# A change to a kernel

A Trainium2 kernel in raw Bass for eight cores. Each change is traced through the code before it is run; then its result is given, and at the end why.

## The inputs

From the reference program:

~~~python
D_MODEL = 1024
BATCH = 8
SEQ = 2048
DEPTH = 1
DEC_BATCH = 128
DEC_SEQ = 8
PAST_LEN = 16384
PAGE_SIZE = 128
D_A = D_MODEL
D_B = D_MODEL
K_A = 3
K_B = 31
PLE_DIM = 256
EPS = 1e-6
LN_EPS = 1e-5
SPLITS = [D_A, 2 * D_A, 3 * D_A, 4 * D_A,
          4 * D_A + D_B, 4 * D_A + 2 * D_B, 4 * D_A + 3 * D_B,
          4 * D_A + 3 * D_B + D_MODEL]
D_IN = 4 * D_A + 3 * D_B + 2 * D_MODEL
kernel_name = "hybrid_shortconv_conformer_conv_decoder_step"
def setup_inputs(seed: int = 0) -> dict:
    key = jax.random.key(seed)
    ks = jax.random.split(key, 24)
    f32 = jnp.float32
    def nrm(k, shape, scale):
        return jax.random.normal(k, shape, f32) * scale
    return {
        "x_prompt": nrm(ks[0], (BATCH, SEQ, D_MODEL), 1.0),
        "x_sample": nrm(ks[1], (DEC_BATCH, DEC_SEQ, D_MODEL), 1.0),
        "state_conv_a": nrm(ks[2], (DEPTH, DEC_BATCH, K_A - 1, D_A), 1.0),
        "state_conv_b": nrm(ks[3], (DEPTH, DEC_BATCH, K_B - 1, D_B), 0.5),
        "p_prompt": nrm(ks[4], (DEPTH, BATCH, SEQ, PLE_DIM), 1.0),
        "p_sample": nrm(ks[5], (DEPTH, DEC_BATCH, DEC_SEQ, PLE_DIM), 1.0),
        "g_mix": 1.0 + nrm(ks[6], (DEPTH, D_MODEL), 0.02),
        "w_in": nrm(ks[7], (DEPTH, D_MODEL, D_IN), D_MODEL ** -0.5),
        "w_conv_a": nrm(ks[8], (DEPTH, K_A, D_A), K_A ** -0.5),
        "w_out_a": nrm(ks[9], (DEPTH, D_A, D_MODEL), D_A ** -0.5),
        "w_conv_b": nrm(ks[10], (DEPTH, K_B, D_B), K_B ** -0.5),
        "b_conv_b": nrm(ks[11], (DEPTH, D_B), 0.02),
        "ln_g": 1.0 + nrm(ks[12], (DEPTH, D_B), 0.02),
        "ln_b": nrm(ks[13], (DEPTH, D_B), 0.02),
        "w_out_b": nrm(ks[14], (DEPTH, D_B, D_MODEL), D_B ** -0.5),
        "w_o": nrm(ks[15], (DEPTH, D_MODEL, D_MODEL), D_MODEL ** -0.5),
        "w_pe": nrm(ks[16], (DEPTH, PLE_DIM, D_MODEL), PLE_DIM ** -0.5),
        "g_ple": 1.0 + nrm(ks[17], (DEPTH, D_MODEL), 0.02),
        "w_pg": nrm(ks[18], (DEPTH, D_MODEL, D_MODEL), D_MODEL ** -0.5),
        "g_final": 1.0 + nrm(ks[19], (D_MODEL,), 0.02),
    }
~~~

## The kernel

This version passes the check below. Parts that the changes do not touch are left out, as marked.

~~~python
import collections
import contextlib
import numpy as np
import concourse.bass as bass
import concourse.mybir as mybir
from concourse.bass_utils import run_bass_kernel_spmd
F32 = mybir.dt.float32
BF16 = mybir.dt.bfloat16
AF = mybir.ActivationFunctionType
ALU = mybir.AluOpType
D = 1024
NCH = 8
EPS = 1e-6
LN_EPS = 1e-5
NTOK = 2176
NP = 1024
NS = 128
TM = NP + NS
# ... lines 19 to 26 left out
BLOCKS = [
    dict(row0=0, t0=0, ns=0, nt=8, g0=0),
    dict(row0=1024, t0=1024, ns=NS, nt=9, g0=8),
]
def token_rows():
    rows = []
    for b in BLOCKS:
        for ph in range(NPH):
            rows += [b["t0"] + NPH * i + ph for i in range(NCOL)]
    rows += list(range(2048, NTOK))
    return np.array(rows)
# ... lines 38 to 54 left out
NU = len(UNITS) // len(BLOCKS)
# ... lines 56 to 74 left out
def pair_order(nt, ahead):
    o = [("A", 0), ("A", 1), ("T", 0)]
    for t in range(nt):
        o += [("pe", t)]
        if ahead and t + 3 == nt:
            o += [("A", nt - 1)]
        o += [("pg", t)]
        if t + 2 < nt and not (ahead and t + 3 == nt):
# ... lines 83 to 101 left out
def x_order():
    o = []
    for b, blk in enumerate(BLOCKS):
        o += [("next", n) for n in FIRST[b]]
        o.append(("own", blk["g0"]))
        for t in range(blk["nt"]):
            if t + 1 < blk["nt"] and not (b == 0 and t == 6):
                o.append(("own", blk["g0"] + t + 1))
# ... lines 110 to 116 left out
NX0 = BLOCKS[0]["nt"] + BLOCKS[1]["nt"]
def turn_counts():
    n, out = [0, 0, 0], {}
    for b, blk in enumerate(BLOCKS):
        for t in range(2, blk["nt"]):
            n[t % 3] += 1
            out[b, t] = n[t % 3]
    return out
TURNS = turn_counts()
def stores_before(b, t):
    return t // 3 + ([3, 3, 2][t % 3] if b == 1 else 0)
XBF = {(b, t): 8 * b + t + 1 for b in range(2) for t in range(8)}
def square_order():
    o = [("h", t) for t in range(8)]
    for b, blk in enumerate(BLOCKS):
        g0, nt = blk["g0"], blk["nt"]
        o += [("n", n) for n in FIRST[b]]
        if b == 0:
            for t in range(5):
                o += [("a", t), ("n", t + 2)] + ([("b", t - 1)] if t > 0 else [])
            o += [("a", 5), ("n", 7), ("b", 4), ("n", 8), ("a", 6), ("a", 7), ("b", 5), ("b", 6), ("b", 7)]
            continue
        for t in range(nt):
            o.append(("a", g0 + t))
# ... lines 141 to 147 stand in the diff
COUNTERS = (
# ... lines 149 to 158 stand in the diff
    + ["rr0", "rr1", "cw0", "cw1", "vh0", "vh1", "vk0", "vk1", "mr", "rs", "u2d0", "u2d1", "u2d2"]
    + ["und0", "und1", "yd0", "yd1", "yd2", "yh0", "yh1", "identf", "vecs", "hist", "hista", "sk", "gfin", "gmix", "pt"]
    + [f"wo{k}" for k in range(NCH)]
    + [f"wp{k}" for k in range(NCH)]
    + ["we0", "we1"]
)
Counters = collections.namedtuple("Counters", COUNTERS)
class Engine:
    def __init__(self, e):
        self.e = e
        self.passed = {}
    def wait_ge(self, sem, value):
        if self.passed.get(sem.name, 0) < value:
            self.e.wait_ge(sem, value)
            self.passed[sem.name] = value
def build_program():
    nc = bass.Bass("TRN2", target_bir_lowering=False)
# ... lines 176 to 179 left out
    x_d = din("x", [NTOK, D])
    pT_d = din("pT", [2, 128, NTOK])
# ... lines 182 to 192 left out
    gfin_d = din("gfin", [128, D])
    gmixb_d = din("gmixb", [128, D])
    ident_d = din("ident", [128, 128])
    y_d = dout("y", [NTOK, D])
# ... lines 197 to 199 left out
    with contextlib.ExitStack() as st:
        def sb(name, shape, dt):
            return st.enter_context(nc.sbuf_tensor("t_" + name, shape, dt))
        class Region:
# ... lines 204 to 206 left out
            def at(self, lo, n, dt):
                size = 4 if dt == F32 else 2
                return (self.f if dt == F32 else self.b)[:, lo // size:lo // size + n]
# ... lines 210 to 215 left out
        ssq = sb("ssq", [128, 64], F32)
        mhalf = sb("mhalf", [128, 1], F32)
        epsc = sb("epsc", [128, 1], F32)
        lnst = sb("lnst", [128, 48], F32)
        rsd = sb("rsd", [128, 64], F32)
# ... lines 221 to 226 left out
        YA = Region("ya", NCH * TM * 2)
        yaT = YA.b.rearrange("p (k n) -> p k n", k=NCH)
        gfin = YA.at(0, D, F32)
        gmixb = YA.at(4096, D, F32)
        pT = YA.at(8192, 2 * TM, BF16).rearrange("p (q n) -> p q n", q=2)
        CB = Region("c", NCH * TM * 4)
# ... lines 233 to 235 left out
        ybuf = [CB.at(o, D, F32) for o in (0, 4096, 12288)]
# ... lines 237 to 245 left out
        TA = Region("ta", 3 * TM * 4)
        tas = [TA.at(TM * 4 * i, TM, F32) for i in range(3)]
        u2T = [TA.at(2048 * i, D, BF16).rearrange("p (k t) -> p k t", k=NCH) for i in range(3)]
# ... lines 249 to 252 left out
        TP = Region("tmp", 6 * TM * 4)
# ... lines 254 to 257 left out
        Bbuf = [TP.at(TM * 4 * (3 + i), D, F32) for i in range(3)]
# ... lines 259 to 278 left out
        pair_out = dict(A=s.hres, T=s.u2c, pe=s.emul, pg=s.gtanh)
# ... lines 280 to 286 left out
        s_yd = [s.yd0, s.yd1, s.yd2]
        def vcol(off, j=0):
            return vecs[:, off + j:off + j + 1]
        def pf(b, kind, j, lo, hi):
            o = 512 * bank_of(b, kind, j)
            return psf[:, o + lo:o + hi]
# ... lines 293 to 317 left out
        def tensor_program(e):
# ... lines 319 to 345 left out
            def from_u(b, kind, j, ready=None):
# ... lines 347 to 349 left out
                for lo, hi in columns(0):
                    if b == 0:
                        pe.wait_ge(s.ut, 8)
                    else:
                        for n in range(lo // 128, hi // 128):
                            pe.wait_ge(s_und[n % 2], 16 * (n // 2 + 1))
                    for k in range(NCH):
                        if ready and lo == 512 and k == 3:
                            weights(t + 1)
                        if ready and lo == 512 and k == 5:
                            ready()
                        if ready and lo == 512 and k == 6:
                            slot_free(t + 1)
                        if b == 1 and lo == 512 and k == 7:
# ... lines 364 to 370 left out
                        i = mm(pf(b, kind, j, lo, hi), w[:, 128 * k:128 * k + 128], uT[:, k, lo:hi], k == 0, k == 7)
                i.then_inc(unit_done[kind], 1)
            def from_y(b, kind, j):
# ... lines 374 to 376 left out
                for k in range(NCH):
                    pe.wait_ge(s.ya if kind == "oa" else s.yb, 8 * b + k + 1)
                    src = yaT if kind == "oa" else ybT
                    for lo, hi in columns(b):
                        i = mm(pf(b, kind, j, lo, hi), w[:, 128 * k:128 * k + 128], src[:, k, lo:hi], k == 0, k == 7)
                i.then_inc(unit_done[kind], 1)
            def conv_ready(b, j):
# ... lines 384 to 386 left out
                else:
                    pe.wait_ge(s.vhist, j + 1)
# ... lines 389 to 394 left out
                else:
                    pe.wait_ge(s.gtanh, 8)
# ... lines 397 to 409 left out
            def head():
                pe.wait_ge(s.zero, 1)
# ... lines 412 to 424 left out
                def part(u, lo, hi):
                    b_, kind, j = UNITS[u]
                    bank = HEAD_BANK[kind, j][lo // 512]
                    w = weights(u)
                    pe.wait_ge(s.ut, hi // 128)
                    for k in range(NCH):
                        i = mm(ps[:, bank, lo % 512:lo % 512 + hi - lo], w[:, 128 * k:128 * k + 128], uT[:, k, lo:hi],
# ... lines 432 to 459 left out
            def pair_free(b, kind, t):
                before = pair_before(b, kind, t)
                if before is not None:
                    okind, ot = before
                    if okind == "T":
                        pe.wait_ge(s.u2c, 3 * b + 3)
                    else:
                        pe.wait_ge(pair_out[okind], BLOCKS[b]["g0"] + ot + 1)
# ... lines 468 to 489 left out
            def gate(b, t):
                pair_free(b, "pg", t)
                p = pair_of(b, "pg", t)
                if t == 1:
                    pe.wait_ge(s.u2c, 3 * b + 3)
# ... lines 495 to 499 left out
                for k, h in order:
                    if t == 0:
                        pe.wait_ge(s.u2c, 3 * b + 1 + k // 4)
                    pe.wait_ge(s.wscaled, 8 * b + k + 1)
                    i = mm(ps[:, p + h, :], u2T[t % 3][:, k, :], wpg_t[k][:, 512 * h:512 * h + 512], k == 0, k == 7)
# ... lines 505 to 508 left out
            def turn_tile(b, t):
                pe.wait_ge(s.xbf, XBF[b, t])
# ... lines 511 to 578 left out
        def scalar_program(e):
            ac = Engine(e)
            def square_rows(kind, i, src, col, n=D, dst=junk):
                ac.wait_ge(s.squared, SQPOS[kind, i])
                e.activation(out=dst[:, 0:n], in_=src, func=AF.Square, scale=0.0625 if kind == "a" else 0.03125,
                             accum_out=ssq[:, col:col + 1]).then_inc(s.squared, 1)
            def head_tanh(j, h):
# ... lines 586 to 589 left out
                e.activation(out=dst[:, 512 * h:512 * h + 512], in_=ps[:, bank, :], func=AF.Tanh,
                             scale=0.5).then_inc(s.e_bg, 1)
            def glu_tanh(b, j):
                c, T = 8 * b + j, NP + BLOCKS[b]["ns"]
                ac.wait_ge(s.bg, c + 3)
                if b == 1 and j == 0:
                    ac.wait_ge(s.eadd, 7)
                ac.wait_ge(s.e_bv, c + 2)
                e.activation(out=t_gate[:, 0:T], in_=pf(b, "bg", j, 0, T), func=AF.Tanh, scale=0.5).then_inc(s.e_bg, 1)
# ... lines 599 to 610 left out
            def sample_history(j):
# ... lines 612 to 614 left out
                e.activation(out=R[v][0:96, :].rearrange("p (g w) -> p g w", w=W)[:, :, 0:NSEQ],
                             in_=RS[v][0:96, :].rearrange("p (g n) -> p g n", n=NSEQ), func=AF.Copy,
                             scale=2.0).then_inc(s.vhist, 1)
            def square_conv(b, j):
# ... lines 619 to 630 left out
                else:
# ... lines 632 to 634 left out
                    if b == 1:
                        ac.wait_ge(s.yout, 8)
                e.activation(out=dst[:, 0:T], in_=cbuf[:, j, 0:T], func=AF.Square, bias=vcol(V_B2, j)).then_inc(s.csq, 1)
            def short_in(b, j):
# ... lines 639 to 642 left out
                if b == 1 and j == 0:
                    ac.wait_ge(s.eadd, 8)
# ... lines 645 to 671 left out
            def short_gate(b, j):
# ... lines 673 to 676 left out
                if b == 1 and j == 0:
                    ac.wait_ge(s.eadd, 7)
                e.activation(out=t_z[:, 0:T], in_=pf(b, "az", j, 0, T), func=AF.Silu).then_inc(s.e_az, 1)
            def merge_gate(b, kind, j):
# ... lines 681 to 698 left out
                e.activation(out=dst[:, 0:T], in_=pf(b, kind, j, 0, T), func=AF.Tanh, scale=0.5).then_inc(
# ... lines 700 to 710 left out
            def norm_silu(b, j):
                T, tx = NP + BLOCKS[b]["ns"], tmp[5 - j % 2]
                ac.wait_ge(s.nadd, 8 * b + j + 1)
                e.activation(out=tx[:, 0:T], in_=tx[:, 0:T], func=AF.Silu, scale=vcol(V_LNG, j),
                             bias=vcol(V_LNB, j)).then_inc(s.ynorm, 1)
            def scale_gate_rows(b, k):
                ac.wait_ge(s_wp[k], 16 * (b + 1))
                e.activation(out=wpg_t[k], in_=wpg_t[k], func=AF.Copy, scale=vcol(V_GPLE, k)).then_inc(s.wscaled, 1)
            def rows_bf16(b, t):
                g = BLOCKS[b]["g0"] + t
                ac.wait_ge(s.hres, g + 1)
                if t in (2, 3):
                    ac.wait_ge(s.turn, 2 * b + t - 1)
                elif t > 3:
                    ac.wait_ge(s_u2d[(t - 2) % 3], 16 * TURNS[b, t - 2])
                e.copy(out=xb[t % 2], in_=Abuf[t % 3]).then_inc(s.xbf, 1)
            def gate_tanh(b, t, h=None):
                g, p = BLOCKS[b]["g0"] + t, pair_of(b, "pg", t)
                lo, hi = (0, D) if h is None else (512 * h, 512 * h + 512)
                ac.wait_ge(s.gate, g + 1 + (h or 0))
                ac.wait_ge(s.ars, g + 1)
                if t >= 3:
                    ac.wait_ge(s.yout, g - 2)
                else:
                    ac.wait_ge(s.m, 8 * b + 8)
                e.activation(out=Bbuf[t % 3][:, lo:hi], in_=psf[:, 512 * p + lo:512 * p + hi], func=AF.Tanh,
                             scale=rsd[:, COL_A + g:COL_A + g + 1]).then_inc(s.gtanh, 1)
            def next_squares(n, ahead=False):
# ... lines 739 to 750 stand in the diff
            for t in range(8):
                ac.wait_ge(s_xh[t], 16)
                square_rows("h", t, cbuf[:, t, 0:D], COL_HEAD + t)
            head_tanh(0, 0)
            head_tanh(0, 1)
            head_tanh(1, 0)
            head_tanh(1, 1)
            for b, blk in enumerate(BLOCKS):
                nt, g0 = blk["nt"], blk["g0"]
                if b == 1:
                    glu_tanh(b, 0)
                    conv_halo(b, 0)
                    glu_tanh(b, 1)
                    conv_halo(b, 1)
                for j in range(NCH):
                    short_in(b, j)
                    if b == 0 and j < 2:
# ... lines 768 to 813 left out
                def row_squares(t):
                    ac.wait_ge(s.eadd, g0 + t + 1)
                    square_rows("b", g0 + t, Bbuf[t % 3], COL_B + g0 + t)
                def own_squares(t):
                    square_rows("a", g0 + t, Abuf[t % 3], COL_A + g0 + t)
# ... lines 819 to 833 left out
                    row_squares(4)
                    next_squares(8)
                    rows_bf16(b, 7)
                    gate_tanh(b, 5)
                    own_squares(6)
                    own_squares(7)
                    gate_tanh(b, 6)
                    row_squares(5)
                    gate_tanh(b, 7)
                    row_squares(6)
                    row_squares(7)
                    continue
                for t in range(nt):
                    if t > 0:
                        gate_tanh(b, t - 1)
                    if t + 1 == nt:
                        ac.wait_ge(s.hres, g0 + nt)
                    own_squares(t)
# ... lines 852 to 870 stand in the diff
                n = 2 * j + h + 1
                dv.wait_ge(s.bv, n)
                dv.wait_ge(s.e_bg, n)
                src = t_gate if j == 0 else t_sq
                lo, hi = 512 * h, 512 * h + 512
                e.scalar_tensor_tensor(out=vt[j][:, lo:hi], in0=src[:, lo:hi], scalar=1.0,
                                       in1=ps[:, HEAD_BANK["bv", j][h], :], op0=ALU.add, op1=ALU.mult).then_inc(s.e_bv, 1)
            def glu_value(b, j):
                c, v, T = 8 * b + j, j % 2, NP + BLOCKS[b]["ns"]
                dv.wait_ge(s.e_bg, c + 3)
                dv.wait_ge(s.bv, c + 3)
                dv.wait_ge(s.zv, c - 1)
                if b == 1 and j < 2:
                    dv.wait_ge(s.hres, 8)
                    dv.wait_ge(s.xnn, 9)
                val = pf(b, "bv", j, 0, NP)
                i = e.scalar_tensor_tensor(out=vt[v][:, :], in0=t_gate[:, 0:NP], scalar=1.0, in1=val[:, 0:NP],
                                           op0=ALU.add, op1=ALU.mult)
                if b == 1:
                    if j >= 2:
                        dv.wait_ge(s.vks, j - 1)
                        dv.wait_ge(s.stap, 8 * (j - 1))
                    e.scalar_tensor_tensor(
                        out=vkeep[v][:, 0:32].rearrange("p (h c) -> p h c", c=2),
                        in0=phases(t_gate[:, 0:NP])[:, :, 62:64], scalar=1.0, in1=phases(val[:, 0:NP])[:, :, 62:64],
                        op0=ALU.add, op1=ALU.mult)
                    i = e.scalar_tensor_tensor(out=vkeep[v][:, 32:160], in0=t_gate[:, NP:T], scalar=1.0,
                                               in1=sf("bv", j), op0=ALU.add, op1=ALU.mult)
# ... lines 899 to 918 left out
            def short_in(b, j):
# ... lines 920 to 926 left out
                i = e.tensor_tensor(out=F[:, 128:1152], in0=pf(b, "ac", j, 0, NP), in1=t_h[:, 0:NP], op=ALU.mult)
                if b == 1:
                    i = e.tensor_tensor(out=F[:, 1184:1312], in0=sf("ac", j), in1=t_h[:, NP:T], op=ALU.mult)
                i.then_inc(s.sext, 1)
            def short_gate(b, j):
# ... lines 932 to 934 left out
                i = e.tensor_tensor(out=t_z[:, 0:NP], in0=pf(b, "ab", j, 0, NP), in1=t_z[:, 0:NP], op=ALU.mult)
                if b == 1:
                    i = e.tensor_tensor(out=t_z[:, NP:T], in0=sf("ab", j), in1=t_z[:, NP:T], op=ALU.mult)
                i.then_inc(s.e_ab, 1)
            def taps(b, j, ks):
# ... lines 940 to 943 left out
                for k in ks:
# ... lines 945 to 950 left out
                    for lo, hi, o in parts:
                        src = F[:, o:o + hi - lo]
                        if k == 0:
                            i = e.tensor_scalar(out=t_tap[:, lo:hi], in0=src, scalar1=wt, scalar2=None, op0=ALU.mult)
                        else:
                            i = e.scalar_tensor_tensor(out=t_tap[:, lo:hi], in0=src, scalar=wt, in1=t_tap[:, lo:hi],
                                                       op0=ALU.mult, op1=ALU.add)
                    i.then_inc(s.tap, 1)
            def short_out(b, j):
# ... lines 960 to 964 left out
                e.tensor_tensor(out=yaT[:, j, 0:T], in0=t_tap[:, 0:T], in1=t_z[:, 0:T], op=ALU.mult).then_inc(s.ya, 1)
            def conv_out(b, j):
# ... lines 967 to 976 left out
                if b == 1:
                    if j > 0:
                        dv.wait_ge(s.csamp, j)
                    else:
                        dv.wait_ge(s.gate, 8)
                        dv.wait_ge(s.squared, SQPOS["b", 7] + 1)
# ... lines 983 to 985 left out
            def conv_turn(b, j):
                c = 8 * b + j
                dv.wait_ge(s.t1, c + 1)
                if b == 1:
                    dv.wait_ge(s.proj, 8)
                    for i in range(3):
                        dv.wait_ge(s_yd[i], 16 * stores_before(1, i))
                e.transpose(out=cbuf[:, j, 0:NP], in_=t_Z[:, 0:NP]).then_inc(s.t2, 1)
            def sample_conv_out(j):
# ... lines 995 to 997 left out
                dv.wait_ge(s.stap, 8 * j + 8)
                e.tensor_tensor(out=cbuf[:, j, NP:TM].rearrange("p (t q) -> p t q", t=8),
                                in0=Zs[:, 512:768].rearrange("p (t q) -> p t q", t=8)[:, :, 0:16],
                                in1=sacc[j % 2].rearrange("p (t q) -> p t q", t=8), op=ALU.add).then_inc(s.csamp, 1)
            def norm_squares(b, j):
# ... lines 1003 to 1005 left out
                e.tensor_tensor(out=accq[:, 0:T], in0=accq[:, 0:T], in1=t_sq[:, 0:T],
                                op=ALU.add).then_inc(s.csumsq, 1)
            def norm_sums(b, j):
# ... lines 1009 to 1012 left out
                if j == 0:
# ... lines 1014 to 1016 left out
                    e.tensor_scalar(out=accs[:, 0:T], in0=cbuf[:, 0, 0:T], scalar1=vcol(V_B2, 0), scalar2=None,
                                    op0=ALU.add).then_inc(s.csum, 1)
                else:
                    dv.wait_ge(s.csum, c)
                    e.scalar_tensor_tensor(out=accs[:, 0:T], in0=cbuf[:, j, 0:T], scalar=vcol(V_B2, j),
                                           in1=accs[:, 0:T], op0=ALU.add, op1=ALU.add).then_inc(s.csum, 1)
                    if (b, j) != (1, 7):
                        norm_squares(b, j)
            def norm_factors(b):
# ... lines 1026 to 1035 left out
                e.tensor_tensor(out=var, in0=mean, in1=mean, op=ALU.mult).then_inc(s.lnv, 1)
                dv.wait_ge(s.lnv, 6 * b + 2)
                e.scalar_tensor_tensor(out=var, in0=sqs.rearrange("p (c k) -> p c k", k=32)[:, :, 0],
                                       scalar=4.0 * LN_EPS, in1=var, op0=ALU.add, op1=ALU.subtract).then_inc(s.lnv, 1)
                dv.wait_ge(s.lnr, b + 1)
                e.tensor_copy(out=sqs.rearrange("p (c k) -> p c k", k=32),
                              in_=root.unsqueeze(2).to_broadcast([128, n, 32]))
                e.scalar_tensor_tensor(out=lnst[:, 32:32 + n], in0=mean, scalar=-1.0, in1=root, op0=ALU.mult,
                                       op1=ALU.mult).then_inc(s.lnv, 1)
# ... lines 1045 to 1050 left out
            def merged(b, kind, j):
                c, T = 8 * b + j, NP + BLOCKS[b]["ns"]
                if kind == "oa":
# ... lines 1054 to 1058 left out
                    e.scalar_tensor_tensor(out=tas[j % 3][:, 0:T], in0=g[:, 0:T], scalar=1.0, in1=pf(b, "oa", j, 0, T),
                                           op0=ALU.add, op1=ALU.mult).then_inc(s.e_oa, 1)
# ... lines 1061 to 1064 left out
                e.scalar_tensor_tensor(out=g[:, 0:T], in0=g[:, 0:T], scalar=1.0, in1=pf(b, "ob", j, 0, T),
                                       op0=ALU.add, op1=ALU.mult).then_inc(s.e_ob, 1)
                dv.wait_ge(s.e_ob, c + 1)
                dv.wait_ge(s.e_oa, c + 1)
                e.tensor_tensor(out=mT[:, j, 0:T], in0=tas[j % 3][:, 0:T], in1=g[:, 0:T],
                                op=ALU.add).then_inc(s.m, 1)
            def norm(b, j):
# ... lines 1072 to 1076 left out
                e.scalar_tensor_tensor(out=tx[:, 0:T], in0=cbuf[:, j, 0:T], scalar=vcol(V_B2, j), in1=accs[:, 0:T],
                                       op0=ALU.add, op1=ALU.mult).then_inc(s.nmul, 1)
                dv.wait_ge(s.nmul, c + 1)
                e.tensor_tensor(out=tx[:, 0:T], in0=tx[:, 0:T], in1=accq[:, 0:T], op=ALU.add).then_inc(s.nadd, 1)
            def norm_out(b, j):
                c, T, tx = 8 * b + j, NP + BLOCKS[b]["ns"], tmp[5 - j % 2]
                dv.wait_ge(s.ynorm, c + 1)
                dv.wait_ge(s.e_zb, c + 1)
                e.tensor_tensor(out=ybT[:, j, 0:T], in0=tx[:, 0:T], in1=tmp[1 + j % 3][:, 0:T],
                                op=ALU.mult).then_inc(s.yb, 1)
            def last_rows_bf16():
# ... lines 1088 to 1092 left out
                e.scalar_tensor_tensor(out=halves(xb[0]), in0=ps[:, p:p + 2, :], scalar=0.5, in1=halves(xs[k]),
                                       op0=ALU.mult, op1=ALU.add).then_inc(s.xlast, 1)
            def tile_turned(b, t):
                dv.wait_ge(s.turn, 2 * b + t + 1)
                src = psb[:, pair_of(b, "T", 0) + t, :].rearrange("p (k t) -> p k t", t=128)
                for ks in ((slice(0, 4), slice(4, 8)) if t == 0 else (slice(0, 8),)):
                    e.tensor_copy(out=u2T[t][:, ks, :], in_=src[:, ks, :]).then_inc(s.u2c, 1)
            def residual(b, t):
                g, p = BLOCKS[b]["g0"] + t, pair_of(b, "A", t)
# ... lines 1102 to 1104 left out
                if t >= 3:
                    dv.wait_ge(s.xbf, g - 2)
                    dv.wait_ge(s.squared, SQPOS["a", g - 3] + 1)
                    dv.wait_ge(s.eadd, g - 2)
                e.scalar_tensor_tensor(out=halves(Abuf[t % 3]), in0=ps[:, p:p + 2, :], scalar=0.5, in1=halves(xs[k]),
                                       op0=ALU.mult, op1=ALU.add).then_inc(s.hres, 1)
            def gated(b, t, h=None):
                g, p = BLOCKS[b]["g0"] + t, pair_of(b, "pe", t)
                B = Bbuf[t % 3]
                lo, hi = (0, D) if h is None else (512 * h, 512 * h + 512)
                dv.wait_ge(s.emb, g + 1)
                dv.wait_ge(s.gtanh, g + 1 + (h or 0))
                e.scalar_tensor_tensor(out=B[:, lo:hi], in0=B[:, lo:hi], scalar=1.0,
                                       in1=psf[:, 512 * p + lo:512 * p + hi], op0=ALU.add,
                                       op1=ALU.mult).then_inc(s.emul, 1)
            def embedded(b, t, h=None):
                g = BLOCKS[b]["g0"] + t
                A, B = Abuf[t % 3], Bbuf[t % 3]
                lo, hi = (0, D) if h is None else (512 * h, 512 * h + 512)
# ... lines 1124 to 1132 stand in the diff
                dv.wait_ge(s.brs, g + 1)
                dv.wait_ge(s.gfin, 16 * (b + 1))
                before = stores_before(b, t)
                if before > 0:
                    dv.wait_ge(s_yd[t % 3], 16 * before)
                if t < 3:
                    dv.wait_ge(s.ob, 8 * b + 8)
                e.scalar_tensor_tensor(out=ybuf[t % 3][:, lo:hi], in0=Bbuf[t % 3][:, lo:hi],
                                       scalar=rsd[:, COL_B + g:COL_B + g + 1], in1=gfin[:, lo:hi], op0=ALU.mult,
                                       op1=ALU.mult).then_inc(s.yout, 1)
            def next_rows(n):
                k, there = x_slot("next", n)
                dv.wait_ge(s.nrs, n + 1)
                dv.wait_ge(s.gmix, 16)
                dv.wait_ge(s_xs[k], there)
                if n >= 2:
                    dv.wait_ge(s_und[n % 2], 16 * (n // 2))
                else:
                    dv.wait_ge(s.nadd, 8)
                e.scalar_tensor_tensor(out=xn[n % 2], in0=xs[k], scalar=rsd[:, COL_N + n:COL_N + n + 1], in1=gmixb,
                                       op0=ALU.mult, op1=ALU.mult).then_inc(s.xnn, 1)
            e.memset(mhalf[:], -0.5)
            e.memset(epsc[:], EPS)
            e.memset(Zv[:, 0:512], 0.0).then_inc(s.zero, 1)
# ... lines 1157 to 1163 left out
            e.tensor_scalar(out=vecs[:, V_B2:V_B2 + 8], in0=vecs[:, V_B2:V_B2 + 8], scalar1=2.0, scalar2=None,
                            op0=ALU.mult).then_inc(s.init, 1)
            def head_scale(t):
                dv.wait_ge(s_xh[t], 16)
                dv.wait_ge(s.hrs, t + 1)
                if t >= 4:
                    dv.wait_ge(s.turned, t - 3)
                e.tensor_scalar(out=xh[t % 4], in0=cbuf[:, t, 0:D], scalar1=rsd[:, COL_HEAD + t:COL_HEAD + t + 1],
                                scalar2=None, op0=ALU.mult).then_inc(s.xn, 1)
            def head_turned(t):
                dv.wait_ge(s.turned, t + 1)
                e.tensor_tensor(
# ... lines 1176 to 1178 left out
                    op=ALU.mult).then_inc(s.ut, 1)
# ... lines 1180 to 1191 left out
            for b, blk in enumerate(BLOCKS):
                nt, g0 = blk["nt"], blk["g0"]
# ... lines 1194 to 1264 left out
                if b == 0:
                    next_rows(2)
                    for t in range(1, 5):
# ... lines 1268 to 1271 left out
                        out_rows(b, t - 1)
# ... lines 1273 to 1277 left out
                    out_rows(b, 4)
                    next_rows(8)
                    gated(b, 5)
                    embedded(b, 5)
                    gated(b, 6)
                    embedded(b, 6)
                    out_rows(b, 5)
                    gated(b, 7)
                    embedded(b, 7)
                    out_rows(b, 6)
                    out_rows(b, 7)
                    continue
                for t in range(1, nt - 1):
                    gated(b, t - 1)
                    if t + 2 < nt:
                        residual(b, t + 1)
                    else:
                        last_rows_bf16()
# ... lines 1296 to 1302 stand in the diff
                if b == 1:
# ... lines 1304 to 1316 stand in the diff
            po = Engine(e)
            def weight(t):
                if t >= len(UNITS):
                    return
                if t >= NRING:
                    b, kind, j = UNITS[t - NRING]
                    po.wait_ge(unit_done[kind], unit_count(b, kind, j))
                e.dma_start(out=ring[t % NRING][:, :], in_=w_src(t)).then_inc(s_w[t % NRING], 16)
            made = [0]
            def inv_root(kind, i, col, out_sem):
                po.wait_ge(s.squared, SQPOS[kind, i] + 1)
                e.tensor_scalar(out=ssq[:, col:col + 1], in0=ssq[:, col:col + 1],
                                scalar1=4.0 * EPS if kind == "a" else EPS, scalar2=None,
                                op0=ALU.add).then_inc(s.msq, 1)
                made[0] += 1
                po.wait_ge(s.msq, made[0])
                e.tensor_tensor(out=rsd[:, col:col + 1], in0=ssq[:, col:col + 1], in1=mhalf[:, 0:1],
                                op=ALU.pow).then_inc(out_sem, 1)
            def conv_weight(b, j):
                c, v = 8 * b + j, j % 2
                if j >= 2:
                    po.wait_ge(s.conv, c - 1)
                elif b == 1:
                    po.wait_ge(s.proj, 8)
                e.dma_start(out=wcv[v][0:96, :], in_=w_cv[j, :, :]).then_inc(s_cw[v], 16)
            def sample_history(j):
                v = j % 2
                if j >= 2:
                    po.wait_ge(s.vhist, j - 1)
                else:
                    po.wait_ge(s.proj, 8)
                e.dma_start(out=RS[v][0:96, :], in_=sb_d[j, :, :]).then_inc(s_vh[v], 16)
            def sample_taps(j):
                v = j % 2
                new = vkeep[v][:, 32:160]
                po.wait_ge(s.e_bv, 8 + j + 3)
                po.wait_ge(s.gate, 8)
                if j >= 2:
                    po.wait_ge(s.csamp, j - 1)
                    po.wait_ge(s_vk[v], 16 * (j // 2))
                if j > 0:
                    po.wait_ge(s.stap, 8 * j)
                e.tensor_tensor(out=sprod.rearrange("p (d n) -> p d n", d=8),
                                in0=new.unsqueeze(1).to_broadcast([128, 8, NS]),
                                in1=vecs[:, V_WB + 8 * j:V_WB + 8 * j + 8].unsqueeze(2).to_broadcast([128, 8, NS]),
                                op=ALU.mult).then_inc(s.stap, 1)
                for d in range(1, 8):
                    po.wait_ge(s.stap, 8 * j + d)
                    if d == 1:
                        e.tensor_tensor(out=sacc[v][:, 16:NS], in0=sprod[:, 16:NS], in1=sprod[:, NS:2 * NS - 16],
                                        op=ALU.add)
                        i = e.tensor_copy(out=sacc[v][:, 0:16], in_=sprod[:, 0:16])
                    else:
                        i = e.tensor_tensor(out=sacc[v][:, 16 * d:NS], in0=sacc[v][:, 16 * d:NS],
                                            in1=sprod[:, NS * d:NS * (d + 1) - 16 * d], op=ALU.add)
                    i.then_inc(s.stap, 1)
                e.tensor_scalar(out=vkout[v][:, :], in0=vkeep[v][:, :], scalar1=0.5, scalar2=None,
                                op0=ALU.mult).then_inc(s.vks, 1)
            def resident(b, n):
                po.wait_ge(s.conv, 8 * b + 8)
                if b == 0:
                    po.wait_ge(s.vkept, 8)
# ... lines 1379 to 1386 left out
            def norm_root(b):
                n = (NP + BLOCKS[b]["ns"]) // 128
                po.wait_ge(s.lnv, 6 * b + 3)
                e.tensor_tensor(out=lnst[:, 16:16 + n], in0=lnst[:, 0:n], in1=mhalf[:, 0:1].to_broadcast([128, n]),
                                op=ALU.pow).then_inc(s.lnr, 1)
            po.wait_ge(s.zero, 1)
            for t in range(8):
                inv_root("h", t, COL_HEAD + t, s.hrs)
# ... lines 1395 to 1398 left out
            for b, blk in enumerate(BLOCKS):
                nt, g0, n0 = blk["nt"], blk["g0"], b * NU
                nres = 0
                for t in range(n0, n0 + NU):
                    kind, j = UNITS[t][1:]
                    weight(t + NRING)
                    if kind == "oa" and j == 7:
                        T = NP + blk["ns"]
                        po.wait_ge(s.oa, 8 * b + 8)
# ... lines 1408 to 1410 left out
                    if kind == "ga" and j == 0:
                        norm_root(b)
                        po.wait_ge(s.lnv, 6 * b + 6)
# ... lines 1414 to 1425 left out
                            nres = n + 1
                for n in FIRST[b]:
                    inv_root("n", n, COL_N + n, s.nrs)
                if b == 0:
                    for t in range(6):
                        inv_root("a", t, COL_A + t, s.ars)
                        inv_root("n", t + 2, COL_N + t + 2, s.nrs)
                        if t > 0:
                            inv_root("b", t - 1, COL_B + t - 1, s.brs)
                    inv_root("n", 8, COL_N + 8, s.nrs)
                    inv_root("a", 6, COL_A + 6, s.ars)
                    inv_root("a", 7, COL_A + 7, s.ars)
                    inv_root("b", 5, COL_B + 5, s.brs)
                    conv_weight(1, 0)
                    sample_history(0)
                    inv_root("b", 6, COL_B + 6, s.brs)
                    conv_weight(1, 1)
# ... lines 1443 to 1452 stand in the diff
                r = BLOCKS[b]["row0"] + 128 * t
                return slice(r, r + 128)
            def x_load(i):
                what, n = XORDER[i]
                k = i % NXS
                if i >= NXS:
                    owhat, on = XORDER[i - NXS]
                    if owhat == "own":
                        sp.wait_ge(s.hres, on + 1)
                    else:
                        sp.wait_ge(s.xnn, on + 1)
                if k == 4:
                    sp.wait_ge(s.ob, 8 if i < NX0 else 16)
                src = rows(1, n) if what == "next" else rows(0, n) if n < 8 else rows(1, n - 8)
                e.dma_start(out=xs[k], in_=x_d[src, :]).then_inc(s_xs[k], 16)
            e.dma_start(out=cbuf[:, 0, 0:D], in_=x_d[0:128, :]).then_inc(s.xh0, 16)
            e.dma_start(out=vecs[:], in_=vecs_d).then_inc(s.vecs, 16)
            for i in range(1, 8):
                e.dma_start(out=cbuf[:, i, 0:D], in_=x_d[128 * i:128 * i + 128, :]).then_inc(s_xh[i], 16)
            def shifted(b, j):
                c, v = 8 * b + j, j % 2
                sp.wait_ge(s.tt, c + 1)
                if b == 1:
                    sp.wait_ge(s.vhalo, j + 1)
                else:
                    sp.wait_ge(s.init, 1)
                if j >= 2:
                    sp.wait_ge(s.conv, c - 1)
                elif b == 1:
                    sp.wait_ge(s.gate, 8)
# ... lines 1483 to 1488 left out
            def kept_out(j):
                v = j % 2
                sp.wait_ge(s.vks, j + 1)
                e.dma_start(out=vk_d[128 * j:128 * j + 128, :], in_=vkout[v][:]).then_inc(s_vk[v], 16)
            def turn_rows(b, t):
                if t < 8:
                    sp.wait_ge(s.xbf, XBF[b, t])
                else:
                    sp.wait_ge(s.xlast, 1)
                if t >= 3:
                    sp.wait_ge(s.gate, BLOCKS[b]["g0"] + t - 2)
                e.dma_start_transpose(out=u2T[t % 3], in_=xb[t % 2]).then_inc(s_u2d[t % 3], 16)
            def turn_next(n):
                sp.wait_ge(s.xnn, n + 1)
                sp.wait_ge(s.gb, 8)
                e.dma_start_transpose(out=uT[:, :, 128 * n:128 * n + 128], in_=xn[n % 2]).then_inc(s_und[n % 2], 16)
            nl = 0
            for b, blk in enumerate(BLOCKS):
                nt, g0 = blk["nt"], blk["g0"]
# ... lines 1508 to 1519 left out
                if b == 1:
                    sp.wait_ge(s.skept, 16)
                    e.dma_start(out=sk_d, in_=skeep[:]).then_inc(s.sk, 16)
                sp.wait_ge(s.lnv, 6 * b + 6)
                spread_factors(e, b, (0, 1), s.rs)
                sp.wait_ge(s.tap, 24 * (b + 1))
                sp.wait_ge(s.slast, 8 * (b + 1))
                sp.wait_ge(s.skept, 8 * (b + 1))
                sp.wait_ge(s.tt, 8 * (b + 1))
# ... lines 1529 to 1532 left out
                sp.wait_ge(s.oa, 8 * b + 8)
# ... lines 1534 to 1542 left out
                    turn_next(n)
                    if nl < cap:
                        x_load(nl)
                        nl += 1
                e.dma_start(out=gfin, in_=gfin_d).then_inc(s.gfin, 16)
                if b == 1:
                    e.dma_start(out=hist_d, in_=sbn_d[:, 8 * D:30 * D]).then_inc(s.hist, 16)
                turned_next = [[n] for n in range(2, 9)] + [[]] if b == 0 else NEXT[b]
                for t in range(nt):
                    if t + 1 < nt:
                        if t > 0:
                            turn_rows(b, t + 1)
                        if nl < cap:
                            x_load(nl)
                            nl += 1
                    for n in turned_next[t]:
                        turn_next(n)
# ... lines 1560 to 1573 stand in the diff
            sp.wait_ge(s.vk1, 16 * 4)
# ... lines 1575 to 1581 stand in the diff
        block.scalar(scalar_program)
        block.vector(vector_program)
        block.gpsimd(gpsimd_program)
        block.sync(sync_program)
    return nc
_CACHE = {}
def kernel(x_prompt, x_sample, state_conv_a, state_conv_b, p_prompt, p_sample,
           g_mix, w_in, w_conv_a, w_out_a, w_conv_b, b_conv_b, ln_g, ln_b,
           w_out_b, w_o, w_pe, g_ple, w_pg, g_final):
    f = lambda a: np.ascontiguousarray(np.asarray(a, dtype=np.float32))
    x_prompt, x_sample = f(x_prompt), f(x_sample)
    state_conv_a, state_conv_b = f(state_conv_a), f(state_conv_b)
    p_prompt, p_sample = f(p_prompt), f(p_sample)
    NC = 8
    vecs = np.zeros((128, NV), np.float32)
    def fm(v):
        return f(v).reshape(8, 128).T
    vecs[:, V_GMIX:V_GMIX + 8] = fm(g_mix[0])
# ... lines 1600 to 1609 left out
    for s in range(3):
        for pi in range(NPH):
            for po in range(NPH):
                d = NPH * (2 - s) + po - pi
                if 0 <= d < 31:
                    for c in range(2):
                        cv[:, s, pi, c, :, po, c] = wcb[30 - d, :, :, c]
# ... lines 1617 to 1624 left out
    shared = dict(w_in=tiled(w_in[0]), w_oa=tiled(w_out_a[0]), w_ob=tiled(w_out_b[0]), w_cv=cv,
                  w_o=f(w_o[0]), w_pg=f(w_pg[0]), w_pe=f(w_pe[0]), vecs=vecs, gfin=bcast(g_final),
                  gmixb=bcast(g_mix[0]), ident=ident)
    rows = token_rows()
    inv = np.argsort(rows)
    in_maps = []
    for c in range(NC):
# ... lines 1632 to 1635 left out
        m["x"] = np.concatenate([x_prompt[c], xs_], axis=0)[rows]
        m["pT"] = np.ascontiguousarray(np.concatenate([p_prompt[0, c], ps_], axis=0)[rows].T).reshape(2, 128, NTOK)
# ... lines 1638 to 1666 left out
~~~

## The check

Each version is built for the chip and then run in the instruction-level simulator with its race detector on. The run must end, and the outputs must be finite and agree with the reference within bounds. A version can fail by a data race, a semaphore race, a deadlock, NaN or inf, wrong values, a read of memory that it has not written, or a refusal by the build. The simulator fills memory that was never written with NaN and refuses most reads of bytes that still belong to an earlier tile.

## Change 1, to the kernel above

~~~diff
--- before.py
+++ after.py
@@ -141,7 +141,7 @@
             if t > 0:
                 o.append(("b", g0 + t - 1))
         o.append(("b", g0 + nt - 1))
-    return o + [("b", 17)]
+    return o
 SQUARES = square_order()
 SQPOS = {k: i for i, k in enumerate(SQUARES)}
 COL_HEAD, COL_A, COL_B, COL_N = 0, 8, 25, 43
@@ -149,10 +149,10 @@
     ["bg", "bv", "ah", "ac", "az", "ab", "ga", "oa", "zb", "gb", "ob"]
     + ["turned", "conv", "lnsum", "proj", "turn", "emb", "gate"]
     + ["e_bg", "e_ah", "e_az", "e_ga", "e_zb", "e_gb", "vhalo", "vkept", "shalo", "slast", "skept", "csq"]
-    + ["ynorm", "squared", "xbf", "gtanh", "wscaled", "vhist", "broot"]
+    + ["ynorm", "squared", "xbf", "gtanh", "wscaled", "vhist", "broot", "yact"]
     + ["init", "zero", "xn", "ut", "e_bv", "zv", "tt", "sext", "e_ab", "tap", "ya", "t1", "t2", "t2s", "csamp"]
     + ["csum", "csumsq", "lnv", "e_oa", "e_ob", "m", "nmul", "nadd", "yb", "hres", "ident", "u2c", "emul", "eadd", "yout", "xnn"]
-    + ["stap", "vks", "xlast", "lnr", "msq", "hrs", "ars", "brs", "nrs"]
+    + ["stap", "vks", "xlast", "lnr", "msq", "hrs", "ars", "brs", "nrs", "pmul", "lastsq"]
     + [f"w{k}" for k in range(NRING)]
     + [f"xh{k}" for k in range(8)]
     + [f"xs{k}" for k in range(NXS)]
@@ -739,12 +739,20 @@
                 k, there = x_slot("next", n)
                 ac.wait_ge(s_xs[k], there)
                 square_rows("n", n, xs[k], COL_N + n, dst=xb[1] if ahead else junk)
-            def row_root(g):
-                ac.wait_ge(s.squared, SQPOS["b", g] + 1)
-                if g == 16:
-                    ac.wait_ge(s.zero, 2)
-                e.activation(out=rsd[:, COL_B + g:COL_B + g + 1], in_=ssq[:, COL_B + g:COL_B + g + 1], func=AF.Sqrt,
+            def load_root():
+                e.activation(out=ssq[:, 62:63], in_=epsc[:, 0:1], func=AF.Sqrt)
+            def last_roots():
+                c = COL_B + 15
+                ac.wait_ge(s.squared, SQPOS["b", 15] + 1)
+                ac.wait_ge(s.zero, 2)
+                e.activation(out=rsd[:, c:c + 2], in_=ssq[:, c:c + 2], func=AF.Sqrt,
                              bias=epsc[:, 0:1]).then_inc(s.broot, 1)
+            def weighted_rows(t, lo, hi):
+                g = 8 + t
+                ac.wait_ge(s.pmul, t - 5)
+                ac.wait_ge(s.brs, g + 1)
+                e.activation(out=ybuf[t % 3][:, lo:hi], in_=ybuf[t % 3][:, lo:hi], func=AF.Copy,
+                             scale=rsd[:, COL_B + g:COL_B + g + 1]).then_inc(s.yact, 1)
             e.dma_start(out=identf, in_=ident_d).then_inc(s.identf, 16)
             ac.wait_ge(s.zero, 1)
             e.activation(out=ssq[:, 63:64], in_=epsc[:, 0:1], func=AF.Square)
@@ -852,19 +860,20 @@
                     if t + 2 < nt:
                         rows_bf16(b, t + 1)
                     if t + 1 == nt:
+                        weighted_rows(6, 0, D)
                         gate_tanh(b, t, 0)
                         gate_tanh(b, t, 1)
                     if t > 0:
                         row_squares(t - 1)
                 t = nt - 1
                 if b == 1:
-                    row_root(g0 + t - 1)
-                    for h in range(2):
-                        ac.wait_ge(s.eadd, g0 + nt + h)
-                        square_rows("b", g0 + t + h, Bbuf[t % 3][:, 512 * h:512 * h + 512], COL_B + g0 + t + h, 512)
-                    row_root(g0 + t)
-                    ac.wait_ge(s.yout, g0 + nt + 1)
-                    e.dma_start(out=y_d[NTOK - 128:NTOK, 512:1024], in_=ybuf[t % 3][:, 512:1024]).then_inc(s.yh1, 16)
+                    ac.wait_ge(s.eadd, g0 + t + 1)
+                    square_rows("b", g0 + t, Bbuf[t % 3][:, 0:512], COL_B + g0 + t, 512)
+                    load_root()
+                    last_roots()
+                    weighted_rows(7, 0, 512)
+                    weighted_rows(7, 512, D)
+                    e.dma_start(out=y_d[NTOK - 256:NTOK - 128, 512:1024], in_=ybuf[7 % 3][:, 512:1024]).then_inc(s.yh1, 16)
         def vector_program(e):
             dv = Engine(e)
             def head_value(j, h):
@@ -1124,9 +1133,21 @@
                 dv.wait_ge(s.emul, g + 1 + (h or 0))
                 e.scalar_tensor_tensor(out=B[:, lo:hi], in0=B[:, lo:hi], scalar=0.5, in1=A[:, lo:hi], op0=ALU.mult,
                                        op1=ALU.add).then_inc(s.eadd, 1)
-            def row_reciprocal(g):
-                dv.wait_ge(s.broot, g - 14)
-                e.reciprocal(out=rsd[:, COL_B + g:COL_B + g + 1], in_=rsd[:, COL_B + g:COL_B + g + 1]).then_inc(s.brs, 1)
+            def last_reciprocals():
+                c = COL_B + 15
+                dv.wait_ge(s.broot, 1)
+                e.reciprocal(out=rsd[:, c:c + 2], in_=rsd[:, c:c + 2]).then_inc(s.brs, 2)
+            def last_squares():
+                c = COL_B + 16
+                B = Bbuf[8 % 3][:, 512:1024]
+                dv.wait_ge(s.eadd, 18)
+                dv.wait_ge(s.u2c, 6)
+                e.scalar_tensor_tensor(out=u2T[1].rearrange("p k t -> p (k t)")[:, 0:512], in0=B, scalar=1.0 / D,
+                                       in1=B, op0=ALU.mult, op1=ALU.mult, accum_out=ssq[:, c + 1:c + 2]).then_inc(s.lastsq, 1)
+                dv.wait_ge(s.lastsq, 1)
+                dv.wait_ge(s.squared, SQPOS["b", 16] + 1)
+                e.tensor_tensor(out=ssq[:, c:c + 1], in0=ssq[:, c:c + 1], in1=ssq[:, c + 1:c + 2],
+                                op=ALU.add).then_inc(s.zero, 1)
             def out_rows(b, t, h=None):
                 g = BLOCKS[b]["g0"] + t
                 lo, hi = (0, D) if h is None else (512 * h, 512 * h + 512)
@@ -1296,7 +1317,8 @@
                     embedded(b, t - 1)
                     if t + 2 == nt:
                         residual(b, t + 1)
-                    out_rows(b, t - 1)
+                    if t - 1 < 6:
+                        out_rows(b, t - 1)
                 gated(b, nt - 2)
                 embedded(b, nt - 2)
                 t = nt - 1
@@ -1304,13 +1326,8 @@
                     for h in range(2):
                         gated(b, t, h)
                         embedded(b, t, h)
-                    row_reciprocal(g0 + t - 1)
-                    out_rows(b, t - 1)
-                    c0 = COL_B + g0 + t
-                    dv.wait_ge(s.squared, SQPOS["b", g0 + nt] + 1)
-                    e.tensor_tensor(out=ssq[:, c0:c0 + 1], in0=ssq[:, c0:c0 + 1], in1=ssq[:, c0 + 1:c0 + 2],
-                                    op=ALU.add).then_inc(s.zero, 1)
-                    row_reciprocal(g0 + t)
+                    last_squares()
+                    last_reciprocals()
                     out_rows(b, t, 0)
                     out_rows(b, t, 1)
         def gpsimd_program(e):
@@ -1443,10 +1460,19 @@
                     sample_history(1)
                     inv_root("b", 7, COL_B + 7, s.brs)
                     continue
+                def weight_rows(t):
+                    po.wait_ge(s.eadd, g0 + t + 1)
+                    po.wait_ge(s.gfin, 32)
+                    po.wait_ge(s_yd[t % 3], 16 * stores_before(1, t))
+                    e.tensor_tensor(out=ybuf[t % 3], in0=Bbuf[t % 3], in1=gfin, op=ALU.mult).then_inc(s.pmul, 1)
                 for t in range(nt):
+                    if t + 1 == nt:
+                        weight_rows(6)
+                        inv_root("b", g0 + 6, COL_B + g0 + 6, s.brs)
                     inv_root("a", g0 + t, COL_A + g0 + t, s.ars)
-                    if 0 < t and t + 1 < nt:
+                    if 0 < t and t + 2 < nt:
                         inv_root("b", g0 + t - 1, COL_B + g0 + t - 1, s.brs)
+                weight_rows(7)
         def sync_program(e):
             sp = Engine(e)
             def rows(b, t):
@@ -1560,14 +1586,22 @@
                         if nl < cap:
                             x_load(nl)
                             nl += 1
-                    if t > 0:
-                        sp.wait_ge(s.yout, g0 + t)
+                    if t > 0 and g0 + t < 16:
+                        if g0 + t - 1 == 14:
+                            sp.wait_ge(s.yact, 1)
+                        else:
+                            sp.wait_ge(s.yout, g0 + t)
                         e.dma_start(out=y_d[rows(b, t - 1), :], in_=ybuf[(t - 1) % 3]).then_inc(s_yd[(t - 1) % 3], 16)
-                sp.wait_ge(s.yout, g0 + nt)
                 if b == 0:
+                    sp.wait_ge(s.yout, g0 + nt)
                     e.dma_start(out=y_d[rows(b, nt - 1), :], in_=ybuf[(nt - 1) % 3]).then_inc(s_yd[(nt - 1) % 3], 16)
                 else:
-                    e.dma_start(out=y_d[NTOK - 128:NTOK, 0:512], in_=ybuf[(nt - 1) % 3][:, 0:512]).then_inc(s.yh0, 16)
+                    sp.wait_ge(s.yact, 2)
+                    e.dma_start(out=y_d[rows(b, 7), 0:512], in_=ybuf[7 % 3][:, 0:512]).then_inc(s_yd[7 % 3], 16)
+                    for h in range(2):
+                        sp.wait_ge(s.yout, 15 + h)
+                        e.dma_start(out=y_d[NTOK - 128:NTOK, 512 * h:512 * h + 512],
+                                    in_=ybuf[8 % 3][:, 512 * h:512 * h + 512]).then_inc(s.yh0, 16)
             sp.wait_ge(s.hist, 16)
             sp.wait_ge(s.sk, 16)
             sp.wait_ge(s.vk0, 16 * 4)
@@ -1575,7 +1609,7 @@
             sp.wait_ge(s.yd0, 16 * 6)
             sp.wait_ge(s.yd1, 16 * 6)
             sp.wait_ge(s.yd2, 16 * 4)
-            sp.wait_ge(s.yh0, 16)
+            sp.wait_ge(s.yh0, 32)
             sp.wait_ge(s.yh1, 16)
         block = st.enter_context(nc.Block())
         block.tensor(tensor_program)
~~~

### Trace

1. Hunks in order.
- `square_order` drops `("b", 17)`.
- `COUNTERS` gains `yact`, `pmul`, `lastsq`.
- Scalar: `row_root` becomes `load_root`, `last_roots` and `weighted_rows`. They touch `ssq` columns 62, 40, 41, `rsd` 40 and 41, and `ybuf`.
- Scalar tail: `weighted_rows(6)` before the last `gate_tanh`; a new tail; the `y_d` DMA now takes tile 7's right half.
- Vector: `last_reciprocals` and `last_squares`, with scratch `u2T[1]`; `out_rows` is skipped for tiles 6 and 7 of block 1.
- Pool: `weight_rows(6)` and `weight_rows(7)`; `inv_root("b", 14)` moves to t=8.
- Sync: stores wait on `yact` for tiles 6 and 7; `yh0` ends at 32.

2. Square order. Does anything still index `("b", 17)`? Block 1 ends with `("b", g0 + nt - 1)` = b16. The scalar tail does `row_squares(7)` (b15) in the loop, then one `square_rows("b", 16, ...)`. The positions agree, and the only printed uses of b17 are deleted.

3. `s.brs`. Pool's loop gives b8 to b13 for t=1..6 (`t + 2 < nt` with nt=9), and b14 at t=8. With block 0's eight that makes 15. `last_reciprocals` adds 2, so 17. Waits: `weighted_rows(6)` wants 15, `weighted_rows(7)` wants 16, `out_rows(8)` wants 17. Could the vector's 2 meet the wait for 15 early? It follows `s.broot`, which the scalar raises only after passing the wait for 15. Closed by `dv.wait_ge(s.broot, 1)`. The Trainium skill's overview says compute semaphores step by 1; whether the builder objects to a step of 2 is not shown, a small residual risk.

4. Last mean square. `last_squares` waits `eadd` 18: 8 from block 0, 8 from tiles 0..7 of block 1, 2 halves. It writes `ssq[42]` = sum(B*B/1024) and waits `lastsq` 1. It also waits b16's square, done with scale 0.03125, whose square is also 1/1024. The add raises `zero` to 2, which `last_roots` awaits. Columns 40 and 41 are then both final: column 40 by `squared >= SQPOS["b", 15] + 1`. The halves match in scale. That `accum_out` here sums is taken from its use; the Trainium skill does not say.

5. Scratch `u2T[1]`. Is it still a matmul operand? Tile 7 uses slot 7%3=1. The vector passed `gated(1,7)`, which needs `gtanh` 16, and `gate_tanh(7)` waited `gate >= 16`, so gate(1,7) has ended. Tile 8 uses slot 2. The DMA write of tile 7 precedes that matmul. No overlap remains.

6. Pool's products. `weight_rows(6)`: `eadd` 15, `gfin` 32, `s_yd[0]` 16*(2+3)=80. Stores on yd0 are tiles 0, 3, 6 of block 0 and 0, 3 of block 1: five. `weight_rows(7)`: `eadd` 16 and yd1 80, tiles 1, 4, 7, 1, 4: five. Operands are SBUF fp32, so legal on Pool. Are `Bbuf[0]` or `Bbuf[1]` overwritten later? Tile 8 writes `Bbuf[2]` only, under `yout >= 14`, which is 8 + tiles 0..5, exactly what the vector now gives. The removed `out_rows` lose no later wait here.

7. Cycles. At t=8 scalar runs `gate_tanh(7)`, waits `hres` 17, does `own_squares(8)`, then blocks on `pmul` 1 and `brs` 15. Pool needs `eadd` 15 (vector's `embedded(6)`, before `residual(8)`) and b14's square (scalar's t=7 trip). Both come earlier. Pool then does a16 for `gate_tanh(8)`. The vector's `gated(7)` needs only `gtanh` 16, issued before scalar blocks. On sync, `turn_rows(1,8)` is issued before the `yact` 1 wait in trip t=7. No cycle in the printed waits.

8. Sync's stores. Block 1 trips 1..6 wait `yout` 9..14; trip 7 waits `yact` 1 for tile 6; trip 8 stores nothing. Then `yact` 2 for tile 7's left half, and `yout` 15 and 16 for tile 8. Totals: yd0 6, yd1 6, yd2 4, `yh0` 32, `yh1` 16. All match the final waits.

9. The scalar engine's own store. The printed tail runs, consecutively:
`weighted_rows(7, 0, 512)`, `weighted_rows(7, 512, D)`, then `e.dma_start(out=y_d[NTOK - 256:NTOK - 128, 512:1024], in_=ybuf[7 % 3][:, 512:1024]).then_inc(s.yh1, 16)`.
Rows 1920..2047 are right for tile 7. What orders this DMA after the ACTIVATE that writes `ybuf[1][:, 512:1024]`? That ACTIVATE raises `yact` to 3. Search for a wait for 3: sync has `yact` 1 and `yact` 2, and scalar has none. The deleted tail had `ac.wait_ge(s.yout, g0 + nt + 1)` directly before its DMA; it went with the block and nothing stands in its place.

10. Might the queue order suffice? The PSUM page of the Trainium skill states that the sequencer waits only for prior instructions to be dispatched to the engine, not to complete. Its DMA page puts any semaphore wait on the issuing sequencer before dispatch, while the SDMA engines just consume their queues. The last waits before this DMA are `pmul` 2 and `brs` 16, already passed for the first half; they cover Pool's product, not the scaling. So the DMA may read the half row while ACTIVATE is rewriting it in place. Program order on the scalar queue alone does not close it.

11. Remaining places. `weighted_rows(7, 0, 512)` is covered by sync's `yact` 2; tile 6 by `yact` 1; tile 8's halves by `yout`. `load_root` writes unused column 62. Only step 9 stands open.

12. Weighing. The missing wait is unconditional in the code: a write and a DMA read of `ybuf[1][:, 512:1024]` with no completion edge, which a race detector should flag whatever the timing. Were the read early in fact, tile 7's right half would be unscaled, but the race is met first. The `then_inc(s.brs, 2)` and `accum_out` legality are lesser doubts. Forecast: a data race.

Verdict before the run: it fails with a data race (chance of passing: 7 in 100).

### Result

The version failed with a data race.

~~~text
RaceCondition: Single-core race (core 0)
READ(t_c) without proper synchronization with prior op WRITE(t_c) which is Activation instruction #326, but this READ is only synchronized with Activation instructions through #324. The current op is SDMA packets on HWDGE queue of Activation (qActDynamicHW) engines 0,1,2,3,4,5,6,7,8,9,10,11,12,13,14,15 (#1 on engine 0).
Prior Instruction I-6795 : ACT Activation out=[dt.float32@t_c_set+1536:[[9216, 128], [1, 512]]] in=[dt.float32@t_c_set+1536:[[9216, 128], [1, 512]], 0, dt.float32@t_rsd_set+40:[[64, 128], [1, 1]], 0] func=ActivationFunctionType.Copy  update:S[s_yact]++1
Current Instruction I-6796 : ACT DMACopy out=[dt.float32@y_set+1966592:[[1024, 128], [1, 512]]] in=[dt.float32@t_c_set+1536:[[9216, 128], [1, 512]]] queue=qActDynamicHW mode=Copy oob_is_err=True cce_op=AluOpType.bypass single_packet=False ant_dge_precooked=True  update:S[s_yh1]+=16
~~~

## Trying a fix

Step 9 found this fault. Current instruction I-6796, the scalar queue's store raising `yh1`, reads `t_c` at +1536, which is `ybuf[1][:, 512:1024]`; prior I-6795 is `weighted_rows(7, 512, D)`, Activation #326, beyond the #324 synchronized. A wait for `yact` 3 before the store is required.

~~~diff
--- before.py
+++ after.py
@@ -874,4 +874,5 @@
                     weighted_rows(7, 0, 512)
                     weighted_rows(7, 512, D)
+                    ac.wait_ge(s.yact, 3)
                     e.dma_start(out=y_d[NTOK - 256:NTOK - 128, 512:1024], in_=ybuf[7 % 3][:, 512:1024]).then_inc(s.yh1, 16)
         def vector_program(e):
~~~

`yact` rises only at the three `weighted_rows` calls, all on the scalar engine, so count 3 means that the last half row has been written. The increment comes from an earlier instruction of the same queue, so the wait cannot deadlock. Sync's waits for 1 and 2 stay as they are. The remaining risk is a second fault hidden behind this one, such as the step of 2 on `brs` or the scratch in `u2T[1]`. Chance of passing: 82 in 100.

The patched version passed the check.

The run confirms that the wait for `yact` 3 orders the half-row store after the scaling, and that no other fault was hidden behind the race in this check; the patched version was not run on a chip. The patch cures the fault, because only the third ACTIVATE brings the count to 3. It gives up only the early issue of that one store. Tile 7's left half already waits for `yact` 2 on sync.

## Why change 1 failed

The rule is the one in step 10, from the pages it names: issue order on a queue does not complete an ACTIVATE before a later DMA reads its output, so the issuing queue has to wait for the completion count, or for a count that is raised only after it, or an explicit drain has to stand between the two. Before the change, `ac.wait_ge(s.yout, g0 + nt + 1)` did this for the vector's output. On a chip the DMA could store unscaled values; this was not run.

The trace in hindsight. Steps 9 and 10 decided it, and both hold. At least two lists in the trace are short, without effect on the verdict. Step 1 leaves out `rsd` column 39, which `weighted_rows(6, 0, D)` reads as `COL_B + 14`. Step 7 says that `gated(7)` needs only `gtanh` 16, but `gated` also waits on `emb`.

The patched version keeps `then_inc(s.brs, 2)`, `accum_out` on `scalar_tensor_tensor`, the moved `inv_root` and the Pool products. So the doubt of step 3 about the builder and that of step 4 about the accumulator are settled for this check, as is the absence of a cycle in step 7, which rested on printed waits only. Nothing is thereby shown for the chip.

To carry over. When a change moves a store's producer or deletes a wait before a store, check that the issuing queue still waits for the producer's completion count, here 3, or for a count raised only after that completion, or, where the producer runs on the issuing engine, that an explicit drain stands between the two. This holds also when the producer runs on the engine that issues the DMA.
